# A change to a kernel

A Trainium2 kernel in raw Bass for eight cores. Each change is traced through the code before it is run; then its result is given, and at the end why.

## The inputs

From the reference program:

~~~python
D_MODEL = 1024
BATCH = 16
SEQ = 2048
DEPTH = 2
N_A_LAYERS = DEPTH // 2
N_B_LAYERS = DEPTH - N_A_LAYERS
LRU_WIDTH = 1344
LRU_BLOCKS = 8
LRU_BLOCK_DIM = LRU_WIDTH // LRU_BLOCKS
LRU_CONV_WIDTH = 4
RG_C = 8.0
N_HEADS = 16
N_KV_HEADS = 2
HEAD_DIM = 64
GROUP = N_HEADS // N_KV_HEADS
ROPE_DIM = HEAD_DIM // 4
ROPE_THETA = 500000.0
WINDOW = 128
BLOCK = 128
D_FF = 3 * D_MODEL
FFN_CONV_WIDTH = 3
EPS = 1e-6
MAX_POS_OFFSET = 4096
MASK_VALUE = -1e30
def setup_inputs(seed: int = 0) -> dict:
    key = jax.random.key(seed)
    ks = jax.random.split(key, 32)
    f32 = jnp.float32
    def nrm(k, shape, fan_in):
        return jax.random.normal(k, shape, f32) * (fan_in ** -0.5)
    def gain(k, shape):
        return 1.0 + 0.05 * jax.random.normal(k, shape, f32)
    def bias(k, shape):
        return 0.02 * jax.random.normal(k, shape, f32)
    x = jax.random.normal(ks[0], (BATCH, SEQ, D_MODEL), f32)
    offsets = jax.random.randint(ks[1], (BATCH, 1), 0, MAX_POS_OFFSET, dtype=jnp.int32)
    positions = (offsets + jnp.arange(SEQ, dtype=jnp.int32)[None, :]).astype(jnp.int32)
    u = jax.random.uniform(ks[2], (N_A_LAYERS, LRU_WIDTH), f32, minval=0.9, maxval=0.999)
    s_a = u ** (1.0 / RG_C)
    lam = jnp.log(s_a) - jnp.log1p(-s_a)
    qkv_w = N_HEADS * HEAD_DIM
    kv_w = N_KV_HEADS * HEAD_DIM
    return {
        "x": x,
        "positions": positions,
        "a_norm": gain(ks[3], (N_A_LAYERS, D_MODEL)),
        "a_w_gate": nrm(ks[4], (N_A_LAYERS, D_MODEL, LRU_WIDTH), D_MODEL),
        "a_w_in": nrm(ks[5], (N_A_LAYERS, D_MODEL, LRU_WIDTH), D_MODEL),
        "a_conv_w": nrm(ks[6], (N_A_LAYERS, LRU_CONV_WIDTH, LRU_WIDTH), LRU_CONV_WIDTH),
        "a_conv_b": bias(ks[7], (N_A_LAYERS, LRU_WIDTH)),
        "a_w_rg": nrm(ks[8], (N_A_LAYERS, LRU_BLOCKS, LRU_BLOCK_DIM, LRU_BLOCK_DIM), LRU_BLOCK_DIM),
        "a_b_rg": bias(ks[9], (N_A_LAYERS, LRU_WIDTH)),
        "a_w_ig": nrm(ks[10], (N_A_LAYERS, LRU_BLOCKS, LRU_BLOCK_DIM, LRU_BLOCK_DIM), LRU_BLOCK_DIM),
        "a_b_ig": bias(ks[11], (N_A_LAYERS, LRU_WIDTH)),
        "a_lam": lam,
        "a_w_out": nrm(ks[12], (N_A_LAYERS, LRU_WIDTH, D_MODEL), LRU_WIDTH),
        "kv_norm": gain(ks[13], (D_MODEL,)),
        "w_k": nrm(ks[14], (D_MODEL, kv_w), D_MODEL),
        "w_v": nrm(ks[15], (D_MODEL, kv_w), D_MODEL),
        "k_norm": gain(ks[16], (HEAD_DIM,)),
        "b_norm": gain(ks[17], (N_B_LAYERS, D_MODEL)),
        "b_w_q": nrm(ks[18], (N_B_LAYERS, D_MODEL, qkv_w), D_MODEL),
        "q_norm": gain(ks[19], (N_B_LAYERS, HEAD_DIM)),
        "sinks": 0.5 * jax.random.normal(ks[20], (N_B_LAYERS, N_HEADS), f32),
        "b_w_o": nrm(ks[21], (N_B_LAYERS, qkv_w, D_MODEL), qkv_w),
        "f_norm": gain(ks[22], (DEPTH, D_MODEL)),
        "f_w_up": nrm(ks[23], (DEPTH, D_MODEL, 2 * D_FF), D_MODEL),
        "f_conv_w": nrm(ks[24], (DEPTH, FFN_CONV_WIDTH, 2 * D_FF), FFN_CONV_WIDTH),
        "f_conv_b": bias(ks[25], (DEPTH, 2 * D_FF)),
        "f_w_down": nrm(ks[26], (DEPTH, D_FF, D_MODEL), D_FF),
    }
~~~

## The kernel

This version passes the check below. Parts that the changes do not touch are left out, as marked.

~~~python
import numpy as np
import concourse.bass as bass
import concourse.mybir as mybir
from contextlib import ExitStack
from concourse.bass_utils import run_bass_kernel_spmd
F32 = mybir.dt.float32
BF16 = mybir.dt.bfloat16
I32 = mybir.dt.int32
AF = mybir.ActivationFunctionType
ALU = mybir.AluOpType
NCORES = 8
D = 1024
S = 2048
NSEQ = 2
T = 512
NT = S // T
NB = T // 128
KD = D // 128
LW = 1344
LWP = 1408
NJ = LWP // 128
LBLK = 168
FF = 3072
NPAIR = FF // 128
NH = 16
HD = 64
NCH = KD + 1
EPS = 1e-6
ROPE_DIM = 16
NF = ROPE_DIM // 2
NPC = 128 // NF
ROPE_THETA = 500000.0
TWO_PI = float(2 * np.pi)
NG = 4
NW = 5
TAB_EXP = "natural_log_exp_and_others"
TAB_GELU = "gelu_apprx_tanh_and_others"
def gate_tile_list():
    tiles = []
    for j in range(NJ):
        c0, c1 = j * 128, min(j * 128 + 128, LW)
        b0, b1 = c0 // LBLK, (c1 - 1) // LBLK
        r0, r1 = b0 * LBLK, (b1 + 1) * LBLK
        tiles.append(list(range(r0 // 128, (r1 - 1) // 128 + 1)))
    return tiles
GT = gate_tile_list()
NGT = sum(len(g) for g in GT)
RI_AT = [2 * 128 * 128 * sum(len(g) for g in GT[:j]) for j in range(NJ + 1)]
def attn_jobs(t):
    jobs = []
    for i in range(NB):
        nb = t * NB + i
        kbs = [kb for kb in (nb - 1, nb) if kb >= 0]
        for g in range(2):
            for hg in range(2):
                for n, kb in enumerate(kbs):
                    jobs.append((i, g, hg, n, kb, len(kbs)))
    return jobs
WROWS = {"w_in": 704, "w_gate": 704, "w_ri": 2 * NGT * 8, "w_out": 704, "w_up0": 3072, "w_down0": 1536,
         "w_k": 64, "w_v": 64, "w_q": 512, "w_o": 512, "w_up1": 3072, "w_down1": 1536}
PIECE = {"w_in": 256, "w_gate": 256, "w_ri": 560, "w_out": 352, "w_up0": 512, "w_down0": 384,
         "w_k": 64, "w_v": 64, "w_q": 512, "w_o": 512, "w_up1": 512, "w_down1": 384}
def pieces(n):
    return [(r, min(PIECE[n], WROWS[n] - r)) for r in range(0, WROWS[n], PIECE[n])]
FIRST_CASTS = [("w_in", 0), ("w_in", 1), ("w_gate", 0), ("w_ri", 0), ("w_in", 2), ("w_gate", 1), ("w_gate", 2),
               ("w_out", 0), ("w_out", 1)]
LATER_CASTS = ([("w_up0", 0), ("w_up0", 1), ("w_up0", 2), ("w_up0", 3), ("w_up0", 4), ("w_up0", 5)]
               + [("w_down0", i) for i in range(4)] + [("w_k", 0), ("w_v", 0), ("w_q", 0), ("w_o", 0)]
               + [("w_up1", i) for i in range(6)] + [("w_down1", i) for i in range(4)])
def head_of(light, s, t):
    squares = [("lsq", s, t, light, KD - 1)] if light == "a" else [("lsq", s, t, light, None)]
    norm = [("lnorm", s, t, light)]
    products = [("kxn", s, t), ("lxn", s, t, light)] if light == "a" else [("lxn", s, t, light)]
    return squares, norm, products
# ... lines 75 to 109 left out
    def chain(n):
        return ([("proj", s, t, n)] if n < NCH else []) + ([("ms", s, t, n - 1)] if 0 <= n - 1 < NCH else []) + (
            [("rot", s, t, n - 2)] if 0 <= n - 2 < NCH else [])
# ... lines 113 to 118 left out
    for at, two in zip(steps, jobs):
# ... lines 120 to 125 left out
def jobs_in_twos(t):
    n = len(attn_jobs(t))
    return [(jn, jn + 1) for jn in range(0, n, 2)]
def sums_of(values, t):
    jobs = attn_jobs(t)
    return [("normo",) + u[1:] for u in values if jobs[u[3]][3] == jobs[u[3]][5] - 1]
def merge(a, b):
    out = []
    ia = ib = 0
    while ia < len(a) or ib < len(b):
        if ib >= len(b) or (ia < len(a) and (ia + 1) * len(b) <= (ib + 1) * len(a)):
            out.append(a[ia])
            ia += 1
        else:
            out.append(b[ib])
            ib += 1
    return out
def schedule():
    order = [("xload", 0, 0)] + [("x", 0, 0, blk) for blk in range(NB)] + [("xload", 1, 0)]
    order += [("lsq", 0, 0, "r", None), ("lnorm", 0, 0, "r"), ("lxn", 0, 0, "r")]
    n_slots = 4 * NT * 2 // 2 + 1
    for k in range(n_slots):
        light = ("r" if (k // 2) % 2 == 0 else "a", k % 2, k // 4) if k < n_slots - 1 else None
# ... lines 149 to 167 left out
        for step in range(32):
# ... lines 169 to 183 left out
                order += plan.get(step + 0.5, [])
            if ffn and l == 0 and step > NPAIR:
                order.append(("lsq", s, t, "a", step - NPAIR - 1))
            if k == 0 and step % 3 == 2:
                order.append(("cast", 1))
            if k in (1, 2) and step % 4 == 1:
                order.append(("cast", 1))
        if k == 2:
            order.append(("cast", len(LATER_CASTS)))
        head = []
        nxt = None
        if k + 1 < n_slots - 1:
# ... lines 196 to 229 left out
                n_sq += 1
            body = out
        order += body
    return order
def build_program():
    nc = bass.Bass("TRN2", target_bir_lowering=False)
    es = ExitStack()
    order = schedule()
    def dram_in(name, shape, dt=F32):
        return nc.dram_tensor(name, list(shape), dt, kind="ExternalInput").ap()
    def dram_tmp(name, shape, dt):
        return nc.dram_tensor(name, list(shape), dt, kind="Internal").ap()
    x_d = dram_in("x", [NSEQ, S, D])
    pos_d = dram_in("pos", [NSEQ, S], I32)
    y_d = nc.dram_tensor("y", [NSEQ, S, D], F32, kind="ExternalOutput").ap()
    wf = {n: dram_in(n, [r, 2048]) for n, r in WROWS.items()}
    wb = {n: dram_tmp(n + "_b", [r, 2048], BF16).rearrange("r c -> (r c)") for n, r in WROWS.items()}
# ... lines 247 to 253 left out
    identf_d = dram_in("ident_f", [128, 128])
    cmat_d = dram_in("cmat", [128, 3 * 128])
    invf_d = dram_in("invf", [128, 1])
    ARENA = 53200 * 4
    arena_t = es.enter_context(nc.sbuf_tensor("arena", [128, ARENA // 4], F32))
    base = nc.sbuf_base - ARENA
    place = {"at": base}
    def buf(name, shape, dtype):
        size = int(np.prod(shape)) * (4 if dtype in (F32, I32) else 2)
        tensor = nc.alloc_sbuf_tensor_at(name, [128] + list(shape), dtype, offset=place["at"])
        place["at"] += (size + 31) // 32 * 32
        assert place["at"] <= base + ARENA, name
        return tensor[:]
    h = [buf(f"h{s}", [KD, T], F32) for s in range(NSEQ)]
    identf = buf("identf", [128], F32)
    cmat = buf("cmat_s", [3, 128], BF16)
# ... lines 270 to 290 left out
    wup_s = [buf(f"wup{i}", [KD, 2, 128], BF16) for i in range(3)]
    wd_s = [buf(f"wd{i}", [NPAIR, 128], BF16) for i in range(2)]
    f_xn = buf("fxn", [KD, T], BF16)
    f_rstd = buf("frstd", [T], F32)
    at = place["at"]
    f_sq = buf("fsq", [KD, T], BF16)
    PC = NSEQ * S // NPC
# ... lines 298 to 306 left out
    at = place["at"]
# ... lines 308 to 310 left out
    lw = [buf(f"lw{i}", [NJ * 128], BF16) for i in range(NW)]
    l_xn = buf("lxn", [KD, T], BF16)
    l_rstd = buf("lrstd", [T], F32)
    yo = [buf(f"yo{i}", [2, 512], F32) for i in range(2)]
    Ct = buf("Ct", [T], BF16)
    St = buf("St", [T], F32)
    one = place["at"]
# ... lines 318 to 325 left out
    end = place["at"]
# ... lines 327 to 337 left out
    p_s = [buf(f"pT{i}", [T], BF16) for i in range(4)]
    assert place["at"] <= end
    place["at"] = end
    psum_t = es.enter_context(nc.psum_tensor("psum", [128, 8 * 512], F32))
    ps = [psum_t[:, b * 512:(b + 1) * 512] for b in range(8)]
    def semaphore(name):
        return es.enter_context(nc.semaphore(name))
    bank_full = [semaphore(f"bank_full{b}") for b in range(8)]
    bank_free = [semaphore(f"bank_free{b}") for b in range(8)]
    const_in = semaphore("const_in")
    cmat_in = semaphore("cmat_in")
    cst_set = semaphore("cst_set")
    rder_step = semaphore("rder_step")
    rder_act = semaphore("rder_act")
    sk_set = semaphore("sk_set")
    skb_set = semaphore("skb_set")
    cast_done = {(n, i): semaphore(f"cast_{n}_{i}") for n in WROWS for i in range(len(pieces(n)))}
    xin_in = [semaphore(f"xin_in{i}") for i in range(NB)]
    yo_out = [semaphore(f"yo_out{i}") for i in range(2)]
    lsq_full = semaphore("lsq_full")
    fsq_full = semaphore("fsq_full")
    lrstd_full = semaphore("lrstd_full")
    frstd_full = semaphore("frstd_full")
    lxn_full = semaphore("lxn_full")
    kxn_full = semaphore("kxn_full")
    fxn_full = semaphore("fxn_full")
    rstd_ln = semaphore("rstd_ln")
    lw_in = [semaphore(f"lw_in{i}") for i in range(NW)]
    acc_full = semaphore("acc_full")
    rtail_full = semaphore("rtail_full")
    rhalo_step = semaphore("rhalo_step")
    conv_step = semaphore("conv_step")
    xr_full = semaphore("xr_full")
    tuh_full = semaphore("tuh_full")
    a_full = semaphore("a_full")
    a2_full = semaphore("a2_full")
    sqrt_full = semaphore("sqrt_full")
    u_full = semaphore("u_full")
    y_full = semaphore("y_full")
    state_full = semaphore("state_full")
    ob_full = semaphore("ob_full")
    wup_in = [semaphore(f"wup_in{i}") for i in range(3)]
    wd_in = [semaphore(f"wd_in{i}") for i in range(2)]
    facc_full = semaphore("facc_full")
    ftail_full = semaphore("ftail_full")
    fhalo_step = semaphore("fhalo_step")
    tap_full = semaphore("tap_full")
    halo_full = semaphore("halo_full")
    gelu_full = semaphore("gelu_full")
    actb_full = semaphore("actb_full")
    posi_in = semaphore("posi_in")
    rope_step = semaphore("rope_step")
    sin_full = semaphore("sin_full")
    rope_out = semaphore("rope_out")
    rope_set = semaphore("rope_set")
    rope_in = semaphore("rope_in")
    qsq_full = semaphore("qsq_full")
    rq_ln = semaphore("rq_ln")
    rq_full = semaphore("rq_full")
    head_step = semaphore("head_step")
    rot_full = semaphore("rot_full")
    prob_full = semaphore("prob_full")
    mask_full = semaphore("mask_full")
    pt_free = semaphore("pt_free")
    rec_ln = semaphore("rec_ln")
    rec_full = semaphore("rec_full")
    def cw(j, i):
        return recc[:, j, i:i + 1]
    N_CONST = 7
    nth, kinds = {}, {}
    for u in order:
        nth[u] = kinds.get(u[0], 0)
# ... lines 410 to 421 left out
        elif u[0] in ("lnorm", "fnorm"):
# ... lines 423 to 428 left out
    def before(kind, u):
        i = where[u]
        while i > 0:
            i -= 1
            if order[i][0] == kind:
                return order[i]
        return None
    where = {u: i for i, u in enumerate(order)}
    lw_list, lw_no = [], {}
    for u in order:
        need = []
        if u[0] == "rin":
            need = [("w_in", u[3] * 128 * 1024, 1024)]
        elif u[0] == "rgate":
            need = [("w_gate", u[3] * 128 * 1024, 1024), ("w_ri", RI_AT[u[3]], 256 * len(GT[u[3]]))]
        elif u[0] == "rout":
            need = [("w_out", u[3] * 128 * NJ * 128, NJ * 128)]
        elif u[0] == "proj":
            need = [("w_k", 0, 1024)] if u[3] == 0 else [("w_q", (u[3] - 1) * 128 * 1024, 1024)]
        elif u[0] == "vproj":
            need = [("w_v", 0, 1024)]
        elif u[0] == "oproj":
            need = [("w_o", u[3] * 128 * 1024, 1024)]
        for i, (n, first, cols) in enumerate(need):
            lw_no[(u, i)] = len(lw_list)
            lw_list.append((u, i, n, first, cols))
    bank_of = {}
    bank_uses = [0] * 8
    def tensor_program(pe):
        pe.wait_ge(const_in, 16 * N_CONST)
        pe.wait_ge(cmat_in, 16)
        ring = {"n": 0}
        def take(b, key):
            n = bank_uses[b]
            bank_uses[b] = n + 1
            bank_of[key] = (b, n + 1)
            if n > 0:
                pe.wait_ge(bank_free[b], n)
            return ps[b]
        def light_bank():
            ring["n"] += 1
            return 4 + (ring["n"] - 1) % 4
        def light_weight(u, i):
            n = lw_no[(u, i)]
            pe.wait_ge(lw_in[n % NW], 16 * (n // NW + 1))
            return lw[n % NW].rearrange("p (a b) -> p a b", b=128)
        for u in order:
            kind = u[0]
            if kind == "x":
                _, s, t, blk = u
                pe.wait_ge(xin_in[blk], 16 * (nth[u] // NB + 1))
                for half in range(2):
                    b = light_bank()
# ... lines 482 to 527 left out
            elif kind == "rgate":
# ... lines 529 to 535 left out
                w = light_weight(u, 1)
                pe.wait_ge(xr_full, NJ * (nth[("rin", s, t, 0)] // NJ) + max(GT[j]) + 1)
                for half, key in enumerate(("rg", "ig")):
                    b = light_bank()
# ... lines 540 to 554 left out
            elif kind == "up":
                _, s, l, t, c = u
                n = nth[u]
                w = wup_s[n % 3]
                pe.wait_ge(wup_in[n % 3], 16 * (n // 3 + 1))
                for g in range(2):
                    b = 2 * (c % 2) + g
                    bk = take(b, u + (g,))
# ... lines 563 to 567 left out
            elif kind in ("down0", "down"):
                _, s, l, t, m = u
                n = nth[u]
                b = m % 4
                if kind == "down0":
                    take(b, ("down", s, l, t, m))
                    pe.wait_ge(wd_in[n % 2], 16 * (n // 2 + 1))
                for k in range(NPAIR // 2) if kind == "down0" else range(NPAIR // 2, NPAIR):
                    if m == 0:
                        pe.wait_ge(actb_full, gelu_no[(s, l, t, k)] + 1)
# ... lines 578 to 602 left out
            elif kind == "ms":
                _, s, t, n = u
                bk = take(6, u)
                pe.wait_ge(qsq_full, nth[("proj", s, t, n)] + 1)
                pe.matmul(bk, bones_bf, head_s[n % 5]["qsq"], start=True, stop=True).then_inc(bank_full[6])
            elif kind == "rot":
# ... lines 609 to 665 left out
    def scalar_program(act):
        now = {"table": ""}
        def table(name):
            if now["table"] != name:
                act.preload_act_table_set(name)
                now["table"] = name
# ... lines 672 to 679 left out
        def rstd_of(u, rstd, full, n_used, used):
            b, n = bank_of[u]
            table(TAB_EXP)
            if n_used:
                act.wait_ge(used, n_used)
            act.wait_ge(bank_full[b], n)
            act.activation(out=rstd, in_=ps[b], func=AF.Ln, bias=CE, scale=1.0 / D).then_inc(bank_free[b])
            act.wait_ge(bank_free[b], n)
            act.activation(out=rstd, in_=rstd, func=AF.Exp, scale=-0.5).then_inc(full)
        n_rec = 0
        for u in order:
            kind = u[0]
            if kind == "xload":
# ... lines 693 to 699 left out
                for blk in range(NB):
                    act.dma_start(out=xin[blk], in_=x_d[s, t * T + blk * 128:t * T + (blk + 1) * 128, :]).then_inc(xin_in[blk], 16)
            elif kind == "x":
                _, s, t, blk = u
# ... lines 704 to 707 left out
            elif kind == "o":
                _, s, t, blk = u
                b, n = bank_of[u + (0,)]
                act.wait_ge(bank_full[b], n)
                if nth[u] >= 2:
                    act.wait_ge(yo_out[blk % 2], 16 * (nth[u] // 2))
                act.activation(out=yo[blk % 2][:, 0, :], in_=ps[b], func=AF.Copy).then_inc(bank_free[b])
            elif kind == "store":
                _, s, t, blk = u
                for half in range(2):
# ... lines 718 to 847 left out
            elif kind == "ms":
# ... lines 849 to 851 left out
                table(TAB_EXP)
                act.wait_ge(bank_full[b], nn)
                act.activation(out=rq, in_=ps[b], func=AF.Ln, bias=CE, scale=1.0 / HD).then_inc(bank_free[b])
                act.wait_ge(bank_free[b], nn)
                act.activation(out=rq, in_=rq, func=AF.Exp, scale=-0.5).then_inc(rq_full)
            elif kind == "prob":
# ... lines 858 to 879 left out
    def vector_program(dve):
        for col, val in ((0, EPS), (1, 0.25), (2, 1.0), (3, -float(np.pi))):
            dve.memset(cst[:, col:col + 1], val).then_inc(cst_set)
        dve.wait_ge(const_in, 16 * N_CONST)
        dve.wait_ge(rder_act, 2)
        for i, (in0, mul) in enumerate(((tmpc, -4.0), (recc[:, :, 5], 0.5), (recc[:, :, 6], 0.5))):
            dve.tensor_scalar(out=rder[:, i, :], in0=in0, scalar1=mul, scalar2=None, op0=ALU.mult,
# ... lines 887 to 890 left out
        def add_to_h(u, s, m):
            b, n = bank_of[u]
            dve.wait_ge(bank_full[b], n)
            dve.tensor_tensor(out=h[s][:, m, :], in0=ps[b], in1=h[s][:, m, :], op=ALU.add).then_inc(bank_free[b])
        def normalise(s, gi, xn, rstd, full):
            for k in range(KD):
                dve.scalar_tensor_tensor(out=xn[:, k, :], in0=h[s][:, k, :], scalar=gains[:, gi, k:k + 1], in1=rstd,
                                         op0=ALU.mult, op1=ALU.mult).then_inc(full)
        for u in order:
# ... lines 900 to 906 left out
            elif kind == "o":
                _, s, t, blk = u
                b, n = bank_of[u + (1,)]
                dve.wait_ge(bank_full[b], n)
                if nth[u] >= 2:
                    dve.wait_ge(yo_out[blk % 2], 16 * (nth[u] // 2))
                dve.tensor_copy(out=yo[blk % 2][:, 1, :], in_=ps[b]).then_inc(bank_free[b])
            elif kind == "kxn":
                _, s, t = u
                dve.wait_ge(lrstd_full, nth[("lnorm", s, t, "a")] + 1)
# ... lines 917 to 932 left out
            elif kind == "fxn":
                _, s, l, t = u
                dve.wait_ge(frstd_full, nth[("fnorm", s, l, t)] + 1)
                last = before("up", u)
                if last is not None:
# ... lines 938 to 940 left out
            elif kind == "rin":
# ... lines 942 to 947 left out
                for i in range(2):
                    dve.scalar_tensor_tensor(out=acc[:, 1 + i:T], in0=bk[:, 0:T - 1 - i], scalar=cw(j, 2 - i),
                                             in1=acc[:, 1 + i:T], op0=ALU.mult, op1=ALU.add).then_inc(conv_step)
                    n_cv += 1
                    dve.wait_ge(conv_step, n_cv)
# ... lines 953 to 997 left out
            elif kind == "ropecalc":
# ... lines 999 to 1005 left out
                for i, off in enumerate((0.5, 0.75)):
# ... lines 1007 to 1021 left out
                    dve.wait_ge(rope_step, n_rope)
                    dve.scalar_tensor_tensor(out=zz, in0=zz, scalar=0.0, in1=zz, op0=ALU.is_lt, op1=ALU.add).then_inc(rope_step)
                    n_rope += 1
            elif kind == "ms":
# ... lines 1026 to 1029 left out
                dve.wait_ge(rq_full, nth[u] + 1)
                dve.wait_ge(qsq_full, nth[("proj", s, t, n)] + 1)
                dve.scalar_tensor_tensor(out=hs["qnb"], in0=ps[b], scalar=gain, in1=hs["rq"], op0=ALU.mult,
                                         op1=ALU.mult).then_inc(bank_free[b])
            elif kind == "rot":
# ... lines 1035 to 1037 left out
                if n == 0:
                    dve.wait_ge(rope_in, 128 * (nth[("rope", s, t)] + 1))
                dve.wait_ge(bank_full[b], nn)
                dve.tensor_tensor(out=hs["qsq"], in0=ps[b], in1=St, op=ALU.mult).then_inc(bank_free[b])
                dve.tensor_tensor(out=hs["qnb"], in0=hs["qnb"], in1=Ct, op=ALU.mult).then_inc(head_step)
                n_hs += 1
                dve.wait_ge(bank_free[b], nn)
                dve.wait_ge(head_step, n_hs)
                out = Kf[s][t % 2] if n == 0 else qrot[:, n - 1, :]
                dve.tensor_tensor(out=out, in0=hs["qnb"], in1=hs["qsq"], op=ALU.add).then_inc(rot_full)
            elif kind == "normo":
                _, s, t, jn = u
# ... lines 1050 to 1056 left out
                                  in0=ps[b][:, 0:256].rearrange("p (a b) -> p a b", a=2),
                                  in1=rec.rearrange("p (a b) -> p a b", a=2), op=ALU.mult).then_inc(bank_free[b])
    def gpsimd_program(pool):
        def cast(n, i):
            r, rr = pieces(n)[i]
            dst = wb[n].rearrange("(r c) -> r c", c=2048)[r:r + rr, :].rearrange("(a b) c -> b a c", b=4)
            src = wf[n][r:r + rr, :].rearrange("(a b) c -> b a c", b=4)
            pool.dma_start(out=dst, in_=src).then_inc(cast_done[(n, i)], 16)
        pool.dma_start(out=cmat, in_=cmat_d.rearrange("p (a b) -> p a b", a=3)).then_inc(cmat_in, 16)
        pool.wait_ge(const_in, 16 * N_CONST)
        for blk in range(NB):
            pool.wait_ge(xin_in[blk], 16)
        for n, i in FIRST_CASTS:
            cast(n, i)
        n_cast = n_rh = n_fh = 0
        for u in order:
            kind = u[0]
            if kind == "ropecalc":
                pool.memset(Ct, 1.0).then_inc(rope_set)
                pool.memset(St, 0.0).then_inc(rope_set)
            if kind == "cast":
                for _ in range(u[1]):
                    if n_cast < len(LATER_CASTS):
                        cast(*LATER_CASTS[n_cast])
                        n_cast += 1
            elif kind == "rhalo":
                _, s, t = u
                pool.wait_ge(rtail_full, nth[("rin", s, t - 1, NJ - 1)] + 1)
                last = before("rin", u)
                pool.wait_ge(xr_full, nth[last] + 1)
                tl = tails_r[s]
                def tap(out, x, w):
                    pool.tensor_tensor(out=out, in0=tl[:, :, x], in1=recc[:, :, w], op=ALU.mult).then_inc(rhalo_step)
# ... lines 1090 to 1096 left out
                for out, add in ((0, 0), (1, 1), (0, 2)):
                    pool.wait_ge(rhalo_step, n_rh)
                    pool.tensor_tensor(out=hal_r[:, :, out], in0=hal_r[:, :, out], in1=hal_t[:, :, add],
                                       op=ALU.add).then_inc(rhalo_step)
                    n_rh += 1
            elif kind == "rexp":
# ... lines 1103 to 1110 left out
            elif kind == "rsqrt":
                _, s, t, grp = u
                for j in grp:
                    n = exp_no[(s, t, j)]
                    pool.wait_ge(sqrt_full, n + 1)
                    pool.wait_ge(tuh_full, nth[("rgate", s, t, j)] + 1)
                    pool.tensor_tensor(out=tu_s[j % NG], in0=tu_s[j % NG], in1=s2_s[j % NG], op=ALU.mult).then_inc(u_full)
            elif kind == "rscan":
# ... lines 1119 to 1123 left out
            elif kind == "fhalo":
                _, s, l, t = u
                pool.wait_ge(ftail_full, 2 * nth[("up", s, l, t - 1, NPAIR - 1)] + 2)
                T0, T1 = tails_f[s][l][:, :, 0], tails_f[s][l][:, :, 1]
                pool.tensor_tensor(out=hal[:, :, 1], in0=T1, in1=ffnc[:, l, :, 0], op=ALU.mult).then_inc(fhalo_step)
                pool.tensor_tensor(out=hal[:, :, 0], in0=T1, in1=ffnc[:, l, :, 1], op=ALU.mult).then_inc(fhalo_step)
                pool.tensor_tensor(out=hal2, in0=T0, in1=ffnc[:, l, :, 0], op=ALU.mult).then_inc(fhalo_step)
                n_fh += 3
                pool.wait_ge(fhalo_step, n_fh)
                pool.tensor_tensor(out=hal[:, :, 0], in0=hal[:, :, 0], in1=hal2, op=ALU.add).then_inc(fhalo_step)
                n_fh += 1
                pool.wait_ge(fhalo_step, n_fh)
            elif kind == "up":
                _, s, l, t, c = u
                if t > 0:
                    acc = agv[nth[u] % 4]
                    pool.wait_ge(tap_full, 2 * nth[u] + 2)
                    pool.tensor_tensor(out=acc[:, :, 0:2], in0=acc[:, :, 0:2], in1=hal[:, c:48:NPAIR, :],
                                       op=ALU.add).then_inc(halo_full)
            elif kind == "gelu":
                _, s, l, t, cs = u
                for c in cs:
                    up = ("up", s, l, t, c)
                    acc = agv[nth[up] % 4]
                    pool.wait_ge(gelu_full, gelu_no[(s, l, t, c)] + 1)
                    b, n = bank_of[up + (1,)]
                    pool.wait_ge(bank_free[b], n)
                    if t > 0:
                        pool.wait_ge(halo_full, halo_no[up] + 1)
                    pool.tensor_tensor(out=actb[:, c, :], in0=acc[:, 0, :], in1=acc[:, 1, :], op=ALU.mult).then_inc(actb_full)
            elif kind == "prob":
# ... lines 1155 to 1165 left out
    def sync_program(sp):
        for dst, src in ((identf, identf_d), (gains, gains_d.rearrange("p (a b) -> p a b", a=5)),
                         (recc, recc_d.rearrange("p (a b) -> p a b", a=NJ)),
                         (ffnc, ffnc_d.rearrange("p (a b c) -> p a b c", a=2, b=48)), (qkg, qkg_d), (invf, invf_d),
                         (sk[0:1, :], sinks_d)):
            sp.dma_start(out=dst, in_=src).then_inc(const_in, 16)
        for f in range(NF):
            sp.dma_start(out=posi[f * NPC:(f + 1) * NPC, :],
                         in_=pos_d.rearrange("s (c i) -> (s c) i", i=PC)).then_inc(posi_in, 16)
        cast_seen = {}
        def weight(n, first, cols):
            r1 = (first + 128 * cols - 1) // 2048
            for i, (r, rr) in enumerate(pieces(n)):
                if r <= r1 and (n, i) not in cast_seen:
                    cast_seen[(n, i)] = 1
                    sp.wait_ge(cast_done[(n, i)], 16)
            return wb[n][first:first + 128 * cols].rearrange("(p f) -> p f", p=128)
        for u in order:
            kind = u[0]
            if kind == "rgate" and nth[u] == 0:
                sp.wait_ge(sin_full, 2)
                sp.dma_start(out=sin_d.rearrange("f (c i) -> (f c) i", i=PC), in_=sin_s).then_inc(rope_out, 16)
                sp.dma_start(out=cos_d.rearrange("f (c i) -> (f c) i", i=PC), in_=cos_s).then_inc(rope_out, 16)
            if kind in ("rin", "rgate", "rout", "proj", "vproj", "oproj"):
                i = 0
                while (u, i) in lw_no:
                    n = lw_no[(u, i)]
                    _, _, name, first, cols = lw_list[n]
                    if n >= NW:
                        old, oi = lw_list[n - NW][:2]
                        key = old
                        if old[0] == "rgate":
                            key = old + ("gate" if oi == 0 else "ig",)
                        b, nn = bank_of[key]
                        sp.wait_ge(bank_full[b], nn)
                    sp.dma_start(out=lw[n % NW][:, 0:cols], in_=weight(name, first, cols)).then_inc(lw_in[n % NW], 16)
                    i += 1
            elif kind == "up":
                _, s, l, t, c = u
                n = nth[u]
                if n >= 3:
                    b, nn = bank_of[up_order[n - 3] + (1,)]
                    sp.wait_ge(bank_full[b], nn)
                sp.dma_start(out=wup_s[n % 3], in_=weight(f"w_up{l}", c * 128 * 2048, 2048).rearrange(
                    "p (a g b) -> p a g b", a=KD, g=2)).then_inc(wup_in[n % 3], 16)
            elif kind == "down0":
                _, s, l, t, m = u
                n = nth[u]
                if n >= 2:
                    b, nn = bank_of[down_order[n - 2]]
                    sp.wait_ge(bank_full[b], nn)
                sp.dma_start(out=wd_s[n % 2], in_=weight(f"w_down{l}", m * 128 * NPAIR * 128, NPAIR * 128).rearrange(
                    "p (a b) -> p a b", a=NPAIR)).then_inc(wd_in[n % 2], 16)
            elif kind == "rope":
                _, s, t = u
                n = nth[u]
                if n == 0:
                    sp.wait_ge(rope_set, 2)
                    sp.wait_ge(rope_out, 32)
                else:
                    last = before("rot", u)
                    sp.wait_ge(rot_full, nth[last] + 1)
                at = s * S + t * T
                for row in (0, NF, 64, 64 + NF):
                    sp.dma_start(out=Ct[row:row + NF, :], in_=cos_d[:, at:at + T]).then_inc(rope_in, 16)
                    sp.dma_start(out=St[row:row + NF, :], in_=sin_d[:, at:at + T]).then_inc(rope_in, 16)
        for i in range(2):
            sp.wait_ge(yo_out[i], 16 * (NSEQ * NT * NB // 2))
    up_order = [u for u in order if u[0] == "up"]
    down_order = [u for u in order if u[0] == "down"]
# ... lines 1236 to 1248 left out
def _img(w, kc):
    K, N = w.shape
    assert K == kc * 128
    return np.ascontiguousarray(w.reshape(kc, 128, N).transpose(1, 0, 2).reshape(128, kc * N))
def prepare_shared(inp):
# ... lines 1254 to 1256 left out
    w_in = np.pad(np.asarray(inp["a_w_in"][0], f), ((0, 0), (0, pad)))
    w_gate = np.pad(np.asarray(inp["a_w_gate"][0], f), ((0, 0), (0, pad)))
    def chunked_cols(w):
        return np.ascontiguousarray(w.reshape(KD, 128, NJ, 128).transpose(2, 1, 0, 3).reshape(NJ, 128, KD * 128))
# ... lines 1261 to 1263 left out
    for key in ("a_w_rg", "a_w_ig"):
        wbd = np.zeros((LWP, LWP), f)
        blk = np.asarray(inp[key][0], f)
# ... lines 1267 to 1271 left out
    o["w_ri"] = np.concatenate([tile.reshape(-1) for tile in tiles])
    w_out = np.pad(np.asarray(inp["a_w_out"][0], f), ((0, pad), (0, 0)))
# ... lines 1274 to 1290 left out
    def vimg(v, kc):
        return np.asarray(v, f).reshape(kc, 128).T
# ... lines 1293 to 1295 left out
    def padv(v):
        return np.pad(np.asarray(v, f), (0, pad))
# ... lines 1298 to 1311 left out
    o["qk_g"] = np.ascontiguousarray(np.stack([np.tile(qn, 2), np.tile(kn, 2)], 1))
# ... lines 1313 to 1318 left out
    R = np.zeros((128, 128), f)
# ... lines 1320 to 1330 left out
_CACHE = {}
# ... lines 1332 to 1348 left out
~~~

## The check

Each version is built for the chip and then run in the instruction-level simulator with its race detector on. The run must end, and the outputs must be finite and agree with the reference within bounds. A version can fail by a data race, a semaphore race, a deadlock, NaN or inf, wrong values, a read of memory that it has not written, or a refusal by the build. The simulator fills memory that was never written with NaN and refuses most reads of bytes that still belong to an earlier tile.

## Change 1, to the kernel above

~~~diff
--- before.py
+++ after.py
@@ -58,15 +58,46 @@
     return jobs
 WROWS = {"w_in": 704, "w_gate": 704, "w_ri": 2 * NGT * 8, "w_out": 704, "w_up0": 3072, "w_down0": 1536,
          "w_k": 64, "w_v": 64, "w_q": 512, "w_o": 512, "w_up1": 3072, "w_down1": 1536}
-PIECE = {"w_in": 256, "w_gate": 256, "w_ri": 560, "w_out": 352, "w_up0": 512, "w_down0": 384,
-         "w_k": 64, "w_v": 64, "w_q": 512, "w_o": 512, "w_up1": 512, "w_down1": 384}
-def pieces(n):
-    return [(r, min(PIECE[n], WROWS[n] - r)) for r in range(0, WROWS[n], PIECE[n])]
-FIRST_CASTS = [("w_in", 0), ("w_in", 1), ("w_gate", 0), ("w_ri", 0), ("w_in", 2), ("w_gate", 1), ("w_gate", 2),
-               ("w_out", 0), ("w_out", 1)]
-LATER_CASTS = ([("w_up0", 0), ("w_up0", 1), ("w_up0", 2), ("w_up0", 3), ("w_up0", 4), ("w_up0", 5)]
-               + [("w_down0", i) for i in range(4)] + [("w_k", 0), ("w_v", 0), ("w_q", 0), ("w_o", 0)]
-               + [("w_up1", i) for i in range(6)] + [("w_down1", i) for i in range(4)])
+NSTAGE = 3
+def light_tiles(u):
+    if u[0] == "rin":
+        return [("w_in", u[3] * 128 * 1024, 1024)]
+    if u[0] == "rgate":
+        return [("w_gate", u[3] * 128 * 1024, 1024), ("w_ri", RI_AT[u[3]], 256 * len(GT[u[3]]))]
+    if u[0] == "rout":
+        return [("w_out", u[3] * 128 * NJ * 128, NJ * 128)]
+    if u[0] == "proj":
+        return [("w_k", 0, 1024)] if u[3] == 0 else [("w_q", (u[3] - 1) * 128 * 1024, 1024)]
+    if u[0] == "vproj":
+        return [("w_v", 0, 1024)]
+    if u[0] == "oproj":
+        return [("w_o", u[3] * 128 * 1024, 1024)]
+    return []
+def with_casts(order):
+    ahead = {}
+    uses = []
+    for u in order:
+        for i in range(len(light_tiles(u))):
+            uses.append((u, i))
+    for n, (u, i) in enumerate(uses):
+        if u[1:3] == (0, 0):
+            at = uses[n - 3][0] if n >= 3 else order[0]
+            ahead.setdefault(at, []).append(("wc", "light", u, i))
+    for l in range(2):
+        for c in range(NPAIR):
+            at = ("up", 0, l, 0, c - 2) if c >= 2 else ("fnorm", 0, l, 0)
+            ahead.setdefault(at, []).append(("wc", "up", ("up", 0, l, 0, c), 0))
+        for m in range(KD):
+            for half in range(2):
+                if m < 2:
+                    at = ("up", 0, l, 0, NPAIR - 6 + 2 * m + half)
+                else:
+                    at = ("down0" if half == 0 else "down", 0, l, 0, m - 1)
+                ahead.setdefault(at, []).append(("wc", "down", ("down", 0, l, 0, m), half))
+    out = []
+    for u in order:
+        out += ahead.get(u, []) + [u]
+    return out
 def head_of(light, s, t):
     squares = [("lsq", s, t, light, KD - 1)] if light == "a" else [("lsq", s, t, light, None)]
     norm = [("lnorm", s, t, light)]
@@ -184,12 +215,6 @@
                 order += plan.get(step + 0.5, [])
             if ffn and l == 0 and step > NPAIR:
                 order.append(("lsq", s, t, "a", step - NPAIR - 1))
-            if k == 0 and step % 3 == 2:
-                order.append(("cast", 1))
-            if k in (1, 2) and step % 4 == 1:
-                order.append(("cast", 1))
-        if k == 2:
-            order.append(("cast", len(LATER_CASTS)))
         head = []
         nxt = None
         if k + 1 < n_slots - 1:
@@ -230,9 +255,9 @@
                 n_sq += 1
             body = out
         order += body
-    return order
+    return with_casts(order)
 def build_program():
-    nc = bass.Bass("TRN2", target_bir_lowering=False)
+    nc = bass.Bass("TRN2", target_bir_lowering=False, dynamic_dma_scratch_size=1024)
     es = ExitStack()
     order = schedule()
     def dram_in(name, shape, dt=F32):
@@ -254,7 +279,7 @@
     identf_d = dram_in("ident_f", [128, 128])
     cmat_d = dram_in("cmat", [128, 3 * 128])
     invf_d = dram_in("invf", [128, 1])
-    ARENA = 53200 * 4
+    ARENA = 57040 * 4
     arena_t = es.enter_context(nc.sbuf_tensor("arena", [128, ARENA // 4], F32))
     base = nc.sbuf_base - ARENA
     place = {"at": base}
@@ -311,6 +336,7 @@
     lw = [buf(f"lw{i}", [NJ * 128], BF16) for i in range(NW)]
     l_xn = buf("lxn", [KD, T], BF16)
     l_rstd = buf("lrstd", [T], F32)
+    yo_at = place["at"]
     yo = [buf(f"yo{i}", [2, 512], F32) for i in range(2)]
     Ct = buf("Ct", [T], BF16)
     St = buf("St", [T], F32)
@@ -338,6 +364,13 @@
     p_s = [buf(f"pT{i}", [T], BF16) for i in range(4)]
     assert place["at"] <= end
     place["at"] = end
+    stage = [buf(f"stage{i}", [2048], F32) for i in range(NSTAGE - 1)]
+    place["at"] = yo_at
+    stage.append(buf(f"stage{NSTAGE - 1}", [2048], F32))
+    assert place["at"] <= yo_at + 2 * 2 * 512 * 4
+    place["at"] = one
+    cmatf = buf("cmatf", [3, 128], F32)
+    place["at"] = end
     psum_t = es.enter_context(nc.psum_tensor("psum", [128, 8 * 512], F32))
     ps = [psum_t[:, b * 512:(b + 1) * 512] for b in range(8)]
     def semaphore(name):
@@ -346,12 +379,17 @@
     bank_free = [semaphore(f"bank_free{b}") for b in range(8)]
     const_in = semaphore("const_in")
     cmat_in = semaphore("cmat_in")
+    cmat_set = semaphore("cmat_set")
     cst_set = semaphore("cst_set")
     rder_step = semaphore("rder_step")
     rder_act = semaphore("rder_act")
     sk_set = semaphore("sk_set")
     skb_set = semaphore("skb_set")
-    cast_done = {(n, i): semaphore(f"cast_{n}_{i}") for n in WROWS for i in range(len(pieces(n)))}
+    stage_in = [semaphore(f"stage_in{i}") for i in range(NSTAGE)]
+    w_cast = semaphore("w_cast")
+    lw_out = [semaphore(f"lw_out{i}") for i in range(NW)]
+    wup_out = [semaphore(f"wup_out{i}") for i in range(3)]
+    wd_out = [semaphore(f"wd_out{i}") for i in range(2)]
     xin_in = [semaphore(f"xin_in{i}") for i in range(NB)]
     yo_out = [semaphore(f"yo_out{i}") for i in range(2)]
     lsq_full = semaphore("lsq_full")
@@ -436,27 +474,52 @@
     where = {u: i for i, u in enumerate(order)}
     lw_list, lw_no = [], {}
     for u in order:
-        need = []
-        if u[0] == "rin":
-            need = [("w_in", u[3] * 128 * 1024, 1024)]
-        elif u[0] == "rgate":
-            need = [("w_gate", u[3] * 128 * 1024, 1024), ("w_ri", RI_AT[u[3]], 256 * len(GT[u[3]]))]
-        elif u[0] == "rout":
-            need = [("w_out", u[3] * 128 * NJ * 128, NJ * 128)]
-        elif u[0] == "proj":
-            need = [("w_k", 0, 1024)] if u[3] == 0 else [("w_q", (u[3] - 1) * 128 * 1024, 1024)]
-        elif u[0] == "vproj":
-            need = [("w_v", 0, 1024)]
-        elif u[0] == "oproj":
-            need = [("w_o", u[3] * 128 * 1024, 1024)]
-        for i, (n, first, cols) in enumerate(need):
+        for i, (n, first, cols) in enumerate(light_tiles(u)):
             lw_no[(u, i)] = len(lw_list)
             lw_list.append((u, i, n, first, cols))
+    wc_list = [u for u in order if u[0] == "wc"]
+    wc_no = {(u[2], u[3]): n for n, u in enumerate(wc_list)}
+    loads_of, stores_of, src_cast, last_cast = {}, {}, {}, {}
+    def lay_out(ring_tiles, ring, size, halves):
+        n_load, n_store, cast = [0] * size, [0] * size, [None] * size
+        for n, key in enumerate(ring_tiles):
+            if (key[0], 0) in wc_no if halves == 2 else key in wc_no:
+                n_store[n % size] += halves
+                cast[n % size] = src_cast[(ring, n)] = wc_no[(key[0], 1) if halves == 2 else key]
+            else:
+                n_load[n % size] += 1
+            loads_of[(ring, n)], stores_of[(ring, n)] = n_load[n % size], n_store[n % size]
+            last_cast[(ring, n)] = cast[n % size]
+    lay_out([t[:2] for t in lw_list], "light", NW, 1)
+    lay_out([(u, 0) for u in order if u[0] == "up"], "up", 3, 1)
+    lay_out([(u, 0) for u in order if u[0] == "down"], "down", 2, 2)
+    def tile_of(u):
+        _, ring, v, i = u
+        if ring == "light":
+            n = lw_no[(v, i)]
+            _, _, name, first, cols = lw_list[n]
+            return ring, n, lw[n % NW][:, 0:cols], lw_out[n % NW], name, first, cols, 0, cols
+        n = nth[v]
+        _, _, l, _, c = v
+        if ring == "up":
+            return ring, n, wup_s[n % 3].rearrange("p a g b -> p (a g b)"), wup_out[n % 3], f"w_up{l}", c * 128 * 2048, 2048, 0, 2048
+        half = NPAIR * 64
+        return (ring, n, wd_s[n % 2].rearrange("p a b -> p (a b)")[:, i * half:(i + 1) * half], wd_out[n % 2], f"w_down{l}",
+                c * 128 * NPAIR * 128, NPAIR * 128, i * half, half)
+    def user_before(ring, n):
+        if ring == "light":
+            if n < NW:
+                return None
+            old, oi = lw_list[n - NW][:2]
+            return old + ("gate" if oi == 0 else "ig",) if old[0] == "rgate" else old
+        if ring == "up":
+            return up_order[n - 3] + (1,) if n >= 3 else None
+        return down_order[n - 2] if n >= 2 else None
     bank_of = {}
     bank_uses = [0] * 8
     def tensor_program(pe):
         pe.wait_ge(const_in, 16 * N_CONST)
-        pe.wait_ge(cmat_in, 16)
+        pe.wait_ge(cmat_set, 1)
         ring = {"n": 0}
         def take(b, key):
             n = bank_uses[b]
@@ -470,7 +533,10 @@
             return 4 + (ring["n"] - 1) % 4
         def light_weight(u, i):
             n = lw_no[(u, i)]
-            pe.wait_ge(lw_in[n % NW], 16 * (n // NW + 1))
+            if ("light", n) in src_cast:
+                pe.wait_ge(w_cast, src_cast[("light", n)] + 1)
+            else:
+                pe.wait_ge(lw_in[n % NW], 16 * loads_of[("light", n)])
             return lw[n % NW].rearrange("p (a b) -> p a b", b=128)
         for u in order:
             kind = u[0]
@@ -556,7 +622,10 @@
                 _, s, l, t, c = u
                 n = nth[u]
                 w = wup_s[n % 3]
-                pe.wait_ge(wup_in[n % 3], 16 * (n // 3 + 1))
+                if ("up", n) in src_cast:
+                    pe.wait_ge(w_cast, src_cast[("up", n)] + 1)
+                else:
+                    pe.wait_ge(wup_in[n % 3], 16 * loads_of[("up", n)])
                 for g in range(2):
                     b = 2 * (c % 2) + g
                     bk = take(b, u + (g,))
@@ -571,7 +640,10 @@
                 b = m % 4
                 if kind == "down0":
                     take(b, ("down", s, l, t, m))
-                    pe.wait_ge(wd_in[n % 2], 16 * (n // 2 + 1))
+                    if ("down", n) in src_cast:
+                        pe.wait_ge(w_cast, src_cast[("down", n)] + 1)
+                    else:
+                        pe.wait_ge(wd_in[n % 2], 16 * loads_of[("down", n)])
                 for k in range(NPAIR // 2) if kind == "down0" else range(NPAIR // 2, NPAIR):
                     if m == 0:
                         pe.wait_ge(actb_full, gelu_no[(s, l, t, k)] + 1)
@@ -711,6 +783,8 @@
                 act.wait_ge(bank_full[b], n)
                 if nth[u] >= 2:
                     act.wait_ge(yo_out[blk % 2], 16 * (nth[u] // 2))
+                else:
+                    act.wait_ge(w_cast, len(wc_list))
                 act.activation(out=yo[blk % 2][:, 0, :], in_=ps[b], func=AF.Copy).then_inc(bank_free[b])
             elif kind == "store":
                 _, s, t, blk = u
@@ -880,6 +954,8 @@
     def vector_program(dve):
         for col, val in ((0, EPS), (1, 0.25), (2, 1.0), (3, -float(np.pi))):
             dve.memset(cst[:, col:col + 1], val).then_inc(cst_set)
+        dve.wait_ge(cmat_in, 16)
+        dve.tensor_copy(out=cmat, in_=cmatf).then_inc(cmat_set)
         dve.wait_ge(const_in, 16 * N_CONST)
         dve.wait_ge(rder_act, 2)
         for i, (in0, mul) in enumerate(((tmpc, -4.0), (recc[:, :, 5], 0.5), (recc[:, :, 6], 0.5))):
@@ -910,6 +986,8 @@
                 dve.wait_ge(bank_full[b], n)
                 if nth[u] >= 2:
                     dve.wait_ge(yo_out[blk % 2], 16 * (nth[u] // 2))
+                else:
+                    dve.wait_ge(w_cast, len(wc_list))
                 dve.tensor_copy(out=yo[blk % 2][:, 1, :], in_=ps[b]).then_inc(bank_free[b])
             elif kind == "kxn":
                 _, s, t = u
@@ -1057,28 +1135,24 @@
                                   in0=ps[b][:, 0:256].rearrange("p (a b) -> p a b", a=2),
                                   in1=rec.rearrange("p (a b) -> p a b", a=2), op=ALU.mult).then_inc(bank_free[b])
     def gpsimd_program(pool):
-        def cast(n, i):
-            r, rr = pieces(n)[i]
-            dst = wb[n].rearrange("(r c) -> r c", c=2048)[r:r + rr, :].rearrange("(a b) c -> b a c", b=4)
-            src = wf[n][r:r + rr, :].rearrange("(a b) c -> b a c", b=4)
-            pool.dma_start(out=dst, in_=src).then_inc(cast_done[(n, i)], 16)
-        pool.dma_start(out=cmat, in_=cmat_d.rearrange("p (a b) -> p a b", a=3)).then_inc(cmat_in, 16)
-        pool.wait_ge(const_in, 16 * N_CONST)
-        for blk in range(NB):
-            pool.wait_ge(xin_in[blk], 16)
-        for n, i in FIRST_CASTS:
-            cast(n, i)
-        n_cast = n_rh = n_fh = 0
+        n_rh = n_fh = 0
         for u in order:
             kind = u[0]
             if kind == "ropecalc":
                 pool.memset(Ct, 1.0).then_inc(rope_set)
                 pool.memset(St, 0.0).then_inc(rope_set)
-            if kind == "cast":
-                for _ in range(u[1]):
-                    if n_cast < len(LATER_CASTS):
-                        cast(*LATER_CASTS[n_cast])
-                        n_cast += 1
+            elif kind == "wc":
+                k = nth[u]
+                ring, n, dst, out_sem, _, _, _, at, cols = tile_of(u)
+                pool.wait_ge(stage_in[k % NSTAGE], 16 * (k // NSTAGE + 1))
+                old = user_before(ring, n)
+                if old is not None:
+                    b, nn = bank_of[old]
+                    pool.wait_ge(bank_full[b], nn)
+                stored = stores_of[(ring, n)] - (2 if ring == "down" else 1)
+                if stored:
+                    pool.wait_ge(out_sem, 16 * stored)
+                pool.tensor_copy(out=dst, in_=stage[k % NSTAGE][:, 0:cols]).then_inc(w_cast)
             elif kind == "rhalo":
                 _, s, t = u
                 pool.wait_ge(rtail_full, nth[("rin", s, t - 1, NJ - 1)] + 1)
@@ -1142,6 +1216,8 @@
                                        op=ALU.add).then_inc(halo_full)
             elif kind == "gelu":
                 _, s, l, t, cs = u
+                if nth[u] == 0:
+                    pool.wait_ge(rope_out, 32)
                 for c in cs:
                     up = ("up", s, l, t, c)
                     acc = agv[nth[up] % 4]
@@ -1169,19 +1245,50 @@
                          (ffnc, ffnc_d.rearrange("p (a b c) -> p a b c", a=2, b=48)), (qkg, qkg_d), (invf, invf_d),
                          (sk[0:1, :], sinks_d)):
             sp.dma_start(out=dst, in_=src).then_inc(const_in, 16)
+        sp.dma_start(out=cmatf, in_=cmat_d.rearrange("p (a b) -> p a b", a=3)).then_inc(cmat_in, 16)
         for f in range(NF):
             sp.dma_start(out=posi[f * NPC:(f + 1) * NPC, :],
                          in_=pos_d.rearrange("s (c i) -> (s c) i", i=PC)).then_inc(posi_in, 16)
-        cast_seen = {}
-        def weight(n, first, cols):
-            r1 = (first + 128 * cols - 1) // 2048
-            for i, (r, rr) in enumerate(pieces(n)):
-                if r <= r1 and (n, i) not in cast_seen:
-                    cast_seen[(n, i)] = 1
-                    sp.wait_ge(cast_done[(n, i)], 16)
-            return wb[n][first:first + 128 * cols].rearrange("(p f) -> p f", p=128)
+        at_store = {"n": 0}
+        def rows_of(w, first, cols):
+            return w[first:first + 128 * cols].rearrange("(p f) -> p f", p=128)
+        def store_casts(upto):
+            while at_store["n"] <= upto:
+                k = at_store["n"]
+                _, _, src, out_sem, name, first, cols, at, part = tile_of(wc_list[k])
+                sp.wait_ge(w_cast, k + 1)
+                sp.dma_start(out=rows_of(wb[name], first, cols)[:, at:at + part], in_=src).then_inc(out_sem, 16)
+                at_store["n"] = k + 1
+        stored_at = {}
+        for k, u in enumerate(wc_list):
+            ring, n, _, out_sem, name, first = tile_of(u)[:6]
+            stored_at[(name, first)] = (k, out_sem, stores_of[(ring, n)])
+        seen = set()
+        def weight(ring, n, name, first, cols, out_sem):
+            k, sem, count = stored_at[(name, first)]
+            store_casts(k)
+            if (name, first) not in seen:
+                seen.add((name, first))
+                sp.wait_ge(sem, 16 * count)
+            old = user_before(ring, n)
+            if old is not None:
+                b, nn = bank_of[old]
+                sp.wait_ge(bank_full[b], nn)
+            if stores_of[(ring, n)]:
+                store_casts(last_cast[(ring, n)])
+                sp.wait_ge(out_sem, 16 * stores_of[(ring, n)])
+            return rows_of(wb[name], first, cols)
         for u in order:
             kind = u[0]
+            if kind == "wc":
+                k = nth[u]
+                _, _, _, _, name, first, cols, at, part = tile_of(u)
+                if k >= NSTAGE:
+                    sp.wait_ge(w_cast, k - NSTAGE + 1)
+                src = rows_of(wf[name].rearrange("r c -> (r c)"), first, cols)[:, at:at + part]
+                sp.dma_start(out=stage[k % NSTAGE][:, 0:part], in_=src).then_inc(stage_in[k % NSTAGE], 16)
+                if k >= NSTAGE:
+                    store_casts(k - NSTAGE)
             if kind == "rgate" and nth[u] == 0:
                 sp.wait_ge(sin_full, 2)
                 sp.dma_start(out=sin_d.rearrange("f (c i) -> (f c) i", i=PC), in_=sin_s).then_inc(rope_out, 16)
@@ -1191,31 +1298,22 @@
                 while (u, i) in lw_no:
                     n = lw_no[(u, i)]
                     _, _, name, first, cols = lw_list[n]
-                    if n >= NW:
-                        old, oi = lw_list[n - NW][:2]
-                        key = old
-                        if old[0] == "rgate":
-                            key = old + ("gate" if oi == 0 else "ig",)
-                        b, nn = bank_of[key]
-                        sp.wait_ge(bank_full[b], nn)
-                    sp.dma_start(out=lw[n % NW][:, 0:cols], in_=weight(name, first, cols)).then_inc(lw_in[n % NW], 16)
+                    if ("light", n) not in src_cast:
+                        src = weight("light", n, name, first, cols, lw_out[n % NW])
+                        sp.dma_start(out=lw[n % NW][:, 0:cols], in_=src).then_inc(lw_in[n % NW], 16)
                     i += 1
             elif kind == "up":
                 _, s, l, t, c = u
                 n = nth[u]
-                if n >= 3:
-                    b, nn = bank_of[up_order[n - 3] + (1,)]
-                    sp.wait_ge(bank_full[b], nn)
-                sp.dma_start(out=wup_s[n % 3], in_=weight(f"w_up{l}", c * 128 * 2048, 2048).rearrange(
-                    "p (a g b) -> p a g b", a=KD, g=2)).then_inc(wup_in[n % 3], 16)
+                if ("up", n) not in src_cast:
+                    src = weight("up", n, f"w_up{l}", c * 128 * 2048, 2048, wup_out[n % 3])
+                    sp.dma_start(out=wup_s[n % 3].rearrange("p a g b -> p (a g b)"), in_=src).then_inc(wup_in[n % 3], 16)
             elif kind == "down0":
                 _, s, l, t, m = u
                 n = nth[u]
-                if n >= 2:
-                    b, nn = bank_of[down_order[n - 2]]
-                    sp.wait_ge(bank_full[b], nn)
-                sp.dma_start(out=wd_s[n % 2], in_=weight(f"w_down{l}", m * 128 * NPAIR * 128, NPAIR * 128).rearrange(
-                    "p (a b) -> p a b", a=NPAIR)).then_inc(wd_in[n % 2], 16)
+                if ("down", n) not in src_cast:
+                    src = weight("down", n, f"w_down{l}", m * 128 * NPAIR * 128, NPAIR * 128, wd_out[n % 2])
+                    sp.dma_start(out=wd_s[n % 2].rearrange("p a b -> p (a b)"), in_=src).then_inc(wd_in[n % 2], 16)
             elif kind == "rope":
                 _, s, t = u
                 n = nth[u]
~~~

### Trace

1. Hunks in order.
- `PIECE`, `pieces` and the cast lists go; `light_tiles` and `with_casts` put `("wc", ring, unit, half)` units into `order`.
- The `("cast", …)` units go, and `schedule` returns `with_casts(order)`.
- DMA scratch becomes 1024; `ARENA` becomes 57040*4.
- Three `stage` buffers, the third over `yo`; `cmatf` at `one`.
- Semaphores `cmat_set`, `stage_in`, `w_cast`, `lw_out`, `wup_out`, `wd_out` replace `cast_done`.
- `lay_out`, `tile_of`, `user_before` count loads and stores per slot.
- PE waits on `w_cast` for cast tiles, otherwise on counted loads.
- ACT and DVE wait `len(wc_list)` before the first `yo` writes; DVE converts `cmatf`.
- Pool casts with `tensor_copy`; its startup waits go; the first `gelu` waits `rope_out`.
- SP loads the stages, stores the bf16 tiles and reloads them.

2. Space. 57040*4 = 228160, plus 1024 = 229184. The former sum was 212800 + 16384 = 229184, the same and below 229376. Two new stages take 16384 bytes while the arena grew by 15360, so 1024 bytes must have been spare; the buffer lines that decide this are left out. The third stage is 2048*4 = 8192 bytes, equal to `2 * 2 * 512 * 4`.

3. Does a stage get overwritten before its cast? SP at cast k waits `w_cast >= k - NSTAGE + 1`. At k=3 this is 1, so cast 0 has read slot 0. Pool waits `16 * (k // NSTAGE + 1)`: 16 for k=0, 32 for k=3. Only one load per stage is in flight, so no partial increments mix. The largest part is 2048 columns (`up`); a down half is 24*64 = 1536 and `rout` is 1408. All fit.

4. Slot reuse on Pool. Before writing, Pool waits `bank_full` of `user_before`, then `16 * stored`. Light: n and n-5. Up: n and n-3. Down: n and n-2, with both halves counted. For up tile c=3 the prior tile is c=0; its store is issued by `store_casts(k - NSTAGE)` at the latest, after the stage load of cast k, when `w_cast >= k-2` has been met. For a down tile at half 0, tile m-2 has its halves at k-3 or earlier, both stored by then. `stored` subtracts 2, so it excludes this tile's own halves. That closes both overwriting and this wait cycle.

5. Slot reuse on SP. `weight` stores the cast of the wanted weight and waits for it the first time; it then waits the old user's `bank_full`, calls `store_casts(last_cast[(ring, n)])` and waits all stores of the slot. For two down halves `stored_at` keeps the second, with `count` including both. The Trainium skill's DMA page warns that two DMAs sharing a semaphore can meet an intermediate count. Here the last wait is for the sum of every store issued so far in the slot, and a later store in that slot needs a Pool cast that first waits for the earlier ones. No wait can be met early.

6. PE counts. `lay_out` gives the light key `(u, i)`, the up key `(u, 0)`, and half 1 for down. PE waits `src_cast + 1`, or 16 times the loads alone. Pool increments `w_cast` once per cast in order, so the down wait on half 1 covers half 0. `nth[v]` numbers down tiles as `down_order` does.

7. Could the order deadlock? Light use n is cast ahead of use n-3 and needs the PE use n-5, which is earlier even when an `rgate` holds two uses. Up c is cast ahead of up c-2 and needs c-3. Down 0 and 1 are cast ahead of ups 18 to 21. Down m half 0 sits ahead of `down0` m-1 and needs `down` m-2. For m=2 that is `down` 0, which needs `gelu` units on Pool. If `down0` 1 preceded `down` 0 and a last `gelu`, Pool would hang. The placement lines are left out; the printed `lsq` at step 25 takes k=0, which fits `down` m at step 24+m, so `down` 0 comes first. Left as a small risk.

8. First output. ACT and DVE wait `w_cast >= len(wc_list)` for `nth[u]` 0 and 1, which are the two `yo` buffers. The last cast stands before `("down", 0, 1, 0, 6)`, ahead of the final h of tile (0,0), hence ahead of its `o`. No cycle follows, and the third stage has been read for the last time by then.

9. Removed Pool waits. `const_in` covered `recc` in `rhalo` and `ffnc` in `fhalo`. `rhalo` now waits `rtail_full` and `xr_full`, `fhalo` waits `ftail_full`; these come from products of the PE, which waits `const_in`. The order is carried. The four `xin_in` waits preceded only the removed casts.

10. `cmatf`. SP loads 1536 bytes by a float32-to-float32 DMA, so no cast by DMA is needed; DVE waits `cmat_in`, copies to bf16, and PE waits `cmat_set` before its first instruction. Anything at `one` that follows a PE product is thereby ordered after the read. A writer that needs no PE, such as the one for `tmpc`, would race if it lay there; the placement of `tmpc` is left out.

11. The rope tables. With up tiles now cast by Pool, a first `actb` write might no longer follow SP's `rope_out` DMAs. The added `pool.wait_ge(rope_out, 32)` orders it, and SP issues those DMAs at the first `rgate`, long before. Which buffers overlie `sin_s` is left out.

12. Legality. Pool `tensor_copy` float32 to bf16 is SBUF only. The DMAs are same-dtype from SP, as HWDGE requires. Stores write `[:, at:at + part]` of the same row view that the reload reads, so each byte of `wb` is written before its read.

13. Weighing. No printed line shows a fault. The riskiest new access is Pool's write into a weight slot whose store to DRAM may still be reading it; `pool.wait_ge(out_sem, 16 * stored)` closes it. What remains is unseen placement: `cmatf` at `one`, and `down0` against `down`. The forecast is a pass.

Verdict before the run: it passes the check (chance of passing: 77 in 100).

### Result

The version passed the check. It also gave the right result on a Trainium2 chip.

## Why change 1 passed

A near version deadlocked:

~~~text
DeadlockException: Deadlock detected!
simulate(): machine quiescent with 5 timeline(s) still parked — deadlock:
  Core 0: SP waits for an instruction of its own.
  Core 0: SP is stuck at I-39129 (EventSemaphore, just before kernel.py:1301): lw_out0 (Sem128) is 128 and must be >= 144. SP I-39146 (DMACopy, kernel.py:1259) would add 16, but comes 17 instructions after this wait, on the same engine; 3 more instructions would add to it.
  Core 0: PE is stuck at I-803 (EventSemaphore, just before kernel.py:591): lw_in0 (Sem152) is 0 and must be >= 16. SP I-39130 (DMACopy, kernel.py:1301) would add 16, but comes 1 instruction after I-39129, where SP is stuck; 82 more instructions would add to it.
[cut]
~~~

From that version to this one:

~~~diff
--- before.py
+++ after.py
@@ -480,14 +480,15 @@
     wc_list = [u for u in order if u[0] == "wc"]
     wc_no = {(u[2], u[3]): n for n, u in enumerate(wc_list)}
-    loads_of, stores_of, src_cast = {}, {}, {}
+    loads_of, stores_of, src_cast, last_cast = {}, {}, {}, {}
     def lay_out(ring_tiles, ring, size, halves):
-        n_load, n_store = [0] * size, [0] * size
+        n_load, n_store, cast = [0] * size, [0] * size, [None] * size
         for n, key in enumerate(ring_tiles):
             if (key[0], 0) in wc_no if halves == 2 else key in wc_no:
                 n_store[n % size] += halves
-                src_cast[(ring, n)] = wc_no[(key[0], 1) if halves == 2 else key]
+                cast[n % size] = src_cast[(ring, n)] = wc_no[(key[0], 1) if halves == 2 else key]
             else:
                 n_load[n % size] += 1
             loads_of[(ring, n)], stores_of[(ring, n)] = n_load[n % size], n_store[n % size]
+            last_cast[(ring, n)] = cast[n % size]
     lay_out([t[:2] for t in lw_list], "light", NW, 1)
     lay_out([(u, 0) for u in order if u[0] == "up"], "up", 3, 1)
@@ -1275,4 +1276,5 @@
                 sp.wait_ge(bank_full[b], nn)
             if stores_of[(ring, n)]:
+                store_casts(last_cast[(ring, n)])
                 sp.wait_ge(out_sem, 16 * stores_of[(ring, n)])
             return rows_of(wb[name], first, cols)
~~~

The weak place is SP's first reload into a light slot that earlier held cast tiles. SP is both the engine that issues the stores of cast tiles to DRAM and the one that waits for them. Its routine stores lag: `store_casts(k - NSTAGE)` runs only at a later `wc` unit. `weight`, however, waits for every store counted in the slot, `sp.wait_ge(out_sem, 16 * stores_of[(ring, n)])`.

The near version's message shows the result. `lw_out0` stood at 128, eight stores, and 144, nine, was needed. The ninth, SP I-39146, comes 17 instructions after the wait "on the same engine". PE then waited for `lw_in0` to reach 16, the first load of that slot, which is I-39130, right behind SP's stuck wait.

In this version `lay_out` records `last_cast[(ring, n)]`, and `store_casts(last_cast[(ring, n)])` issues every outstanding store up to that cast just before the wait. Its own `sp.wait_ge(w_cast, k + 1)` needs a Pool cast whose stage load SP issued earlier, since its `wc` unit stands at least ahead of its own use.

The deciding rule is that an engine blocked at a wait cannot reach its own later increment. It comes from the message.

The trace in hindsight. Step 5 decided it: it cites `store_casts(last_cast[(ring, n)])` before the slot's wait, but argues only that no wait "can be met early"; it does not ask whether SP could block ahead of its own store.

Step 13 ranks Pool's write riskiest and credits `pool.wait_ge(out_sem, 16 * stored)`, not the near version's line. Step 4 gives no store-order argument for light slots, where cast and loaded tiles may alternate.

Step 9 is false in its last sentence: the `xin_in` waits "preceded only the removed casts"; they also stood before Pool's whole `for u in order:` loop.

Steps 2, 7, 10 and 11 rested on left-out lines; the pass settles for this build the space total, the `down` order and the placements at `one` and under `actb`.

To carry over. When one engine both issues lagged stores and waits for their count, check that every store in the awaited total is issued before that wait in the engine's own order, including where cast tiles and reloaded tiles share a slot.
